# A change to a kernel

A Trainium2 kernel in Tile. Each change is traced through the code before it is run; then its result is given, and at the end why.

## The inputs

From the reference program:

~~~python
D_MODEL = 2048
BATCH = 1
SEQ = 256
DEPTH = 1
MIX_WIDTH = D_MODEL
POOL_WIDTH = MIX_WIDTH // 2
POOL_WINDOWS = (2, 4, 8, 16)
POOL_GROUP = POOL_WIDTH // len(POOL_WINDOWS)
ATTN_WIDTH = MIX_WIDTH - POOL_WIDTH
HEAD_DIM = 128
N_HEADS = ATTN_WIDTH // HEAD_DIM
DILATED_PATTERNS = ((128, 1), (512, 4), (2048, 16))
MAX_WINDOW = max(w for w, _ in DILATED_PATTERNS)
Q_BLOCK = 128
IN_WIDTH = POOL_WIDTH + 3 * ATTN_WIDTH
D_FF = 4 * D_MODEL
NORM_EPS = 1e-6
kernel_name = "hybrid_pool_dilated_attn_block"
_drawn_inputs = setup_inputs
def setup_inputs(seed: int = 0) -> dict:
    key = jax.random.key(seed)
    ks = jax.random.split(key, 12)
    f32 = jnp.float32
    x = jax.random.normal(ks[0], (BATCH, SEQ, D_MODEL), f32)
    norm_mix_g = 1.0 + 0.05 * jax.random.normal(ks[1], (DEPTH, D_MODEL), f32)
    w_in = jax.random.normal(ks[2], (DEPTH, D_MODEL, IN_WIDTH), f32) * D_MODEL ** -0.5
    pool_w = jax.random.normal(ks[3], (DEPTH, len(POOL_WINDOWS), POOL_GROUP, POOL_GROUP), f32) * POOL_GROUP ** -0.5
    pool_scale = 1.0 + 0.1 * jax.random.normal(ks[4], (DEPTH, POOL_WIDTH), f32)
    pool_out_norm_g = 1.0 + 0.05 * jax.random.normal(ks[5], (DEPTH, POOL_WIDTH), f32)
    attn_out_norm_g = 1.0 + 0.05 * jax.random.normal(ks[6], (DEPTH, ATTN_WIDTH), f32)
    w_out = jax.random.normal(ks[7], (DEPTH, MIX_WIDTH, D_MODEL), f32) * MIX_WIDTH ** -0.5
    norm_mlp_g = 1.0 + 0.05 * jax.random.normal(ks[8], (DEPTH, D_MODEL), f32)
    w_up = jax.random.normal(ks[9], (DEPTH, D_MODEL, D_FF), f32) * D_MODEL ** -0.5
    w_down = jax.random.normal(ks[10], (DEPTH, D_FF, D_MODEL), f32) * D_FF ** -0.5
    norm_final_g = 1.0 + 0.05 * jax.random.normal(ks[11], (D_MODEL,), f32)
    return {"x": x, "norm_mix_g": norm_mix_g, "w_in": w_in, "pool_w": pool_w,
            "pool_scale": pool_scale, "pool_out_norm_g": pool_out_norm_g,
            "attn_out_norm_g": attn_out_norm_g, "w_out": w_out, "norm_mlp_g": norm_mlp_g,
            "w_up": w_up, "w_down": w_down, "norm_final_g": norm_final_g}
def setup_inputs(seed=0):
    import zlib
    import numpy as np
    out = dict(_drawn_inputs(seed))
    spreads = {}
    factors = {}
    for name, (base, spread) in spreads.items():
        noise = np.random.default_rng([zlib.crc32(name.encode()), seed]).standard_normal(out[name].shape)
        drawn = base * np.exp(spread * noise) if base else spread * noise
        out[name] = __import__('jax').numpy.asarray(drawn.astype(out[name].dtype))
    for name, factor in factors.items():
        out[name] = (out[name] * factor).astype(out[name].dtype)
    return out
~~~

## The kernel

This version passes the check below.

~~~python
from contextlib import ExitStack
import concourse.bass as bass
import concourse.tile as tile
from concourse import mybir
from concourse._compat import with_exitstack
F32 = mybir.dt.float32
F32R = mybir.dt.float32r
AF = mybir.ActivationFunctionType
OP = mybir.AluOpType
AX = mybir.AxisListType
P = 128
S = 256
TT = S // P
D = 2048
KT = D // P
POOL = 1024
HD = 128
GROUPS = 4
GW = POOL // GROUPS
DFF = 8192
CA = 512
CB = 256
EPS = 1e-6
SCALE = HD ** -0.5
AHEAD = 4
RAW_AHEAD = 3
@with_exitstack
def hybrid_block(ctx: ExitStack, tc: tile.TileContext, xT, x, w_v, w_qkp, w_out, w_up, w_down,
                 pool_w, pool_scale, g_mix, g_cat, g_mlp, g_final, ident_in, negdist_in, lncount_in, out):
    nc = tc.nc
    ctx.enter_context(tc.manual_schedule())
    const = ctx.enter_context(tc.tile_pool(name="const", bufs=1))
    big = ctx.enter_context(tc.tile_pool(name="big", bufs=1))
    wraw = ctx.enter_context(tc.tile_pool(name="wraw", bufs=RAW_AHEAD + 1))
    wsplit = ctx.enter_context(tc.tile_pool(name="wsplit", bufs=AHEAD + 1))
    work = ctx.enter_context(tc.tile_pool(name="work", bufs=2))
    small = ctx.enter_context(tc.tile_pool(name="small", bufs=2))
    ps_acc = ctx.enter_context(tc.tile_pool(name="ps_acc", bufs=2, space=bass.MemoryType.PSUM))
    ps_tp = ctx.enter_context(tc.tile_pool(name="ps_tp", bufs=2, space=bass.MemoryType.PSUM))
    ps_at = ctx.enter_context(tc.tile_pool(name="ps_at", bufs=1, space=bass.MemoryType.PSUM))
    st = {}
    warm = const.tile([P, 1], F32, name="warm")
    nc.vector.memset(warm, 1.0)
    nc.scalar.activation(warm, warm, AF.Sqrt)
    gmix = const.tile([P, KT], F32, name="gmix")
    nc.scalar.dma_start(gmix, g_mix)
    h_op = big.tile([P, KT, 2, S], F32R, name="h_op", tag="setA")
    x_in = big.tile([P, 2, KT * S], F32, name="x_in", tag="setB")
    xt = x_in[:, 0].rearrange("p (k s) -> p k s", k=KT)
    xrows = x_in[:, 1].rearrange("p (t d) -> p t d", t=TT)
    def put(op, kt, src, gain):
        nc.scalar.activation(op[:, kt, 0], src, AF.Copy, scale=gain)
        nc.vector.scalar_tensor_tensor(op[:, kt, 1], src, gain, op[:, kt, 0].bitcast(F32),
                                       op0=OP.mult, op1=OP.subtract)
    def rsqrt_mean(ssq, n, name):
        m = small.tile([P, TT], F32, name=name + "_m", tag="rs_m")
        nc.vector.tensor_scalar(m, ssq, 1.0 / n, EPS, op0=OP.mult, op1=OP.add)
        s = small.tile([P, TT], F32, name=name + "_s", tag="rs_s")
        nc.scalar.activation(s, m, AF.Sqrt)
        r0 = small.tile([P, TT], F32, name=name + "_r0", tag="rs_r0")
        nc.vector.reciprocal(r0, s)
        t = small.tile([P, TT], F32, name=name + "_t", tag="rs_t")
        nc.vector.tensor_tensor(t, r0, r0, op=OP.mult)
        nc.vector.tensor_tensor(t, t, m, op=OP.mult)
        nc.vector.tensor_scalar(t, t, -0.5, 1.5, op0=OP.mult, op1=OP.add)
        r = const.tile([P, TT], F32, name=name)
        nc.vector.tensor_tensor(r, r0, t, op=OP.mult)
        return r
    order = []
    raws, splits, accs, tasks = {}, {}, {}, {}
    def load(t, pieces=1):
        if t >= len(order):
            return
        raws[t] = wraw.tile([P, 2048], F32, name="raw")
        n = 2048 // pieces
        for i in range(pieces):
            nc.sync.dma_start(raws[t][:, i * n:(i + 1) * n], order[t]["w"][:, i * n:(i + 1) * n])
    def split(s, pieces=1):
        t, half = divmod(s, 2)
        if t >= len(order):
            return
        src = raws[t][:, half * 1024:(half + 1) * 1024]
        hi = wsplit.tile([P, 1024], F32R, name="w_hi")
        lo = wsplit.tile([P, 1024], F32R, name="w_lo")
        splits[s] = (hi, lo)
        n = 1024 // pieces
        for i in range(pieces):
            c = slice(i * n, (i + 1) * n)
            nc.scalar.activation(hi[:, c], src[:, c], AF.Copy)
            nc.vector.tensor_tensor(lo[:, c], src[:, c], hi[:, c].bitcast(F32), op=OP.subtract)
    def products(s):
        t, half = divmod(s, 2)
        o = order[t]
        if half == 0 and o["first"]:
            accs[o["key"]] = ps_acc.tile([P, 2, 512], F32, name="acc")
        acc = accs[o["key"]]
        op = o["operand"]()
        hi, lo = splits.pop(s)
        kts = o["kts"]
        kts = kts[half * len(kts) // 2:(half + 1) * len(kts) // 2]
        for i, kt in enumerate(kts):
            first = o["first"] and half == 0 and i == 0
            last = o["last"] and half == 1 and i == len(kts) - 1
            if o["form"] == "A":
                c = slice(i * CA, (i + 1) * CA)
                for tt in range(TT):
                    q = slice(tt * P, (tt + 1) * P)
                    nc.tensor.matmul(acc[:, tt], op[:, kt, 0, q], hi[:, c], start=first, stop=False)
                    nc.tensor.matmul(acc[:, tt], op[:, kt, 0, q], lo[:, c], start=False, stop=False)
                    nc.tensor.matmul(acc[:, tt], op[:, kt, 1, q], hi[:, c], start=False, stop=last)
            else:
                for b in range(2):
                    c = slice(i * CB + b * P, i * CB + (b + 1) * P)
                    nc.tensor.matmul(acc[:, b], hi[:, c], op[:, kt].rearrange("p a s -> p (a s)"),
                                     start=first, stop=False)
                    nc.tensor.matmul(acc[:, b, S:], lo[:, c], op[:, kt, 0], start=False, stop=last)
    def add_a(w, key, kqs, operand, end):
        for n, kq in enumerate(kqs):
            order.append(dict(form="A", w=w(kq), kts=[kq * 4 + i for i in range(4)], key=key, first=n == 0,
                              last=n == len(kqs) - 1, operand=operand, end=end if n == len(kqs) - 1 else None))
    def add_b(w, key, operand, end):
        for n in range(2):
            order.append(dict(form="B", w=w(n), kts=[n * 8 + i for i in range(8)], key=key, first=n == 0,
                              last=n == 1, operand=operand, end=end if n == 1 else None))
    def at(step, f, *a):
        tasks.setdefault(step, []).append((f, a))
    def joined(key):
        acc = accs.pop(key)
        cross = work.tile([P, 2, S], F32, name="cross", tag="cross")
        nc.scalar.activation(cross, acc[:, :, S:], AF.Copy)
        z = work.tile([P, 2, S], F32, name="z", tag="z")
        nc.vector.tensor_tensor(z, acc[:, :, :S], cross, op=OP.add)
        return z
    def stat_x(tt):
        if tt == 0:
            st["ssx"] = const.tile([P, TT], F32, name="ssx")
        t = xrows[:, tt]
        nc.scalar.activation(t, t, AF.Square, accum_out=st["ssx"][:, tt:tt + 1])
    def norm_x():
        st["rx"] = rsqrt_mean(st["ssx"], D, "rx")
    def spread_rx():
        p = ps_tp.tile([P, S], F32, name="tp")
        for tt in range(TT):
            nc.tensor.transpose(p[:, tt * P:(tt + 1) * P], st["rx"][:, tt:tt + 1].to_broadcast([P, P]), ident)
        st["rrow"] = const.tile([P, S], F32, name="rrow")
        nc.vector.tensor_copy(st["rrow"], p)
    def scaled(key):
        z = joined(key)
        nc.vector.tensor_tensor(z, z, st["rrow"][:, None, :].to_broadcast([P, 2, S]), op=OP.mult)
        return z
    def evac_qk(step, key):
        z = scaled(key)
        t = work.tile([P, 2, 2, S], F32R, name=key[0] + "T", tag=key[0] + "T", bufs=2 if key[0] == "q" else 1)
        st[key] = t
        nc.scalar.activation(t[:, :, 0], z, AF.Copy)
        nc.vector.tensor_tensor(t[:, :, 1], z, t[:, :, 0].bitcast(F32), op=OP.subtract)
        if key[0] == "k":
            for i in range(2):
                h = key[1] * 2 + i
                b = step + 2 + 3 * i
                at(b, scores, h)
                at(b + 3, turn_p, h)
                at(b + 5, weigh, h)
            if key[1] == 3:
                at(step + 11, square_sums, "attn")
    def evac_v(step, key):
        acc = accs.pop(key)
        t = big.tile([P, TT, 2, CA], F32R, name="v_parts", tag="v%d" % key[1])
        st[key] = t
        for tt in range(TT):
            r = st["rx"][:, tt:tt + 1]
            nc.scalar.activation(t[:, tt, 0], acc[:, tt], AF.Copy, scale=r)
            nc.vector.scalar_tensor_tensor(t[:, tt, 1], acc[:, tt], r, t[:, tt, 0].bitcast(F32),
                                           op0=OP.mult, op1=OP.subtract)
    def scores(h):
        q, k = st["q", h // 2][:, h % 2], st["k", h // 2][:, h % 2]
        bias = work.tile([P, 384], F32, name="bias", tag="bias", bufs=1)
        nc.vector.scalar_tensor_tensor(bias, negdist, 2.0 ** -(h + 1), lncount, op0=OP.mult, op1=OP.add)
        p = ps_at.tile([P, 384], F32, name="sc", tag="sc")
        for qs, n, c in ((slice(P, 2 * P), S, slice(0, S)), (slice(0, P), P, slice(S, S + P))):
            nc.tensor.matmul(p[:, c], q[:, 0, qs], k[:, 0, :n], start=True, stop=False)
            nc.tensor.matmul(p[:, c], q[:, 0, qs], k[:, 1, :n], start=False, stop=False)
            nc.tensor.matmul(p[:, c], q[:, 1, qs], k[:, 0, :n], start=False, stop=True)
        s = work.tile([P, 384], F32, name="s", tag="s", bufs=1)
        nc.vector.scalar_tensor_tensor(s, p, SCALE, bias, op0=OP.mult, op1=OP.add)
        m = small.tile([P, TT], F32, name="m", tag="m")
        nc.vector.tensor_reduce(m[:, 1:2], s[:, :S], axis=AX.X, op=OP.max, negate=True)
        nc.vector.tensor_reduce(m[:, 0:1], s[:, S:], axis=AX.X, op=OP.max, negate=True)
        den = small.tile([P, TT], F32, name="den", tag="den")
        e = work.tile([P, 384], F32, name="e", tag="e")
        nc.scalar.activation(e[:, :S], s[:, :S], AF.Exp, bias=m[:, 1:2], accum_out=den[:, 1:2])
        nc.scalar.activation(e[:, S:], s[:, S:], AF.Exp, bias=m[:, 0:1], accum_out=den[:, 0:1])
        rden = small.tile([P, TT], F32, name="rden", tag="rden")
        nc.vector.reciprocal(rden, den)
        nc.vector.tensor_scalar(e[:, :S], e[:, :S], rden[:, 1:2], None, op0=OP.mult)
        nc.vector.tensor_scalar(e[:, S:], e[:, S:], rden[:, 0:1], None, op0=OP.mult)
        st["e", h] = e
    def turn_p(h):
        e = st.pop(("e", h))
        p = ps_tp.tile([P, 384], F32, name="tp")
        for to, of in ((0, 2), (1, 0), (2, 1)):
            nc.tensor.transpose(p[:, to * P:(to + 1) * P], e[:, of * P:(of + 1) * P], ident)
        eT = work.tile([P, 2, 384], F32R, name="eT", tag="eT", bufs=1)
        nc.scalar.activation(eT[:, 0], p, AF.Copy)
        nc.vector.tensor_tensor(eT[:, 1], p, eT[:, 0].bitcast(F32), op=OP.subtract)
        st["eT", h] = eT
    def weigh(h):
        eT = st.pop(("eT", h))
        v = st["v", h // 4]
        c = slice(h % 4 * HD, (h % 4 + 1) * HD)
        p = ps_at.tile([P, S], F32, name="pv", tag="pv")
        for kt, o, e in ((0, slice(0, S), slice(0, S)), (1, slice(P, S), slice(S, S + P))):
            nc.tensor.matmul(p[:, o], v[:, kt, 0, c], eT[:, 0, e], start=kt == 0, stop=False)
            nc.tensor.matmul(p[:, o], v[:, kt, 0, c], eT[:, 1, e], start=False, stop=False)
            nc.tensor.matmul(p[:, o], v[:, kt, 1, c], eT[:, 0, e], start=False, stop=kt == 1)
        put(y_op(), 8 + h, p, gcat[:, 8 + h:9 + h])
        squares("attn", p, 1.0, h == 0)
    def y_op():
        if "y" not in st:
            st["y"] = big.tile([P, KT, 2, S], F32R, name="y_op", tag="setB")
        return st["y"]
    def squares(name, src, scale, first):
        if first:
            st["sq", name] = const.tile([P, S], F32, name="sq_" + name)
            nc.scalar.activation(st["sq", name], src, AF.Square, scale=scale)
        else:
            t = work.tile([P, S], F32, name="sqt", tag="sqt", bufs=1)
            nc.scalar.activation(t, src, AF.Square, scale=scale)
            nc.gpsimd.tensor_tensor(st["sq", name], st["sq", name], t, op=OP.add)
    def square_sums(name):
        p = ps_tp.tile([P, TT], F32, name="tp")
        for tt in range(TT):
            nc.tensor.matmul(p[:, tt:tt + 1], st["sq", name][:, tt * P:(tt + 1) * P], ones, start=True, stop=True)
        st["r", name] = rsqrt_mean(p, POOL, "r_" + name)
    def evac_pool(step, key):
        g = key[1]
        a = u = scaled(key)
        w = 1
        for n in range(g + 1):
            b = work.tile([P, 2, S], F32, name="win", tag="cross")
            nc.vector.tensor_tensor(b[:, :, w:], a[:, :, w:], a[:, :, :S - w], op=OP.add)
            nc.vector.tensor_copy(b[:, :, :w], a[:, :, :w])
            a, w = b, 2 * w
        nc.vector.tensor_tensor(a[:, :, :w], a[:, :, :w], rpos[:, None, :w].to_broadcast([P, 2, w]), op=OP.mult)
        nc.vector.tensor_scalar(a[:, :, w:], a[:, :, w:], 1.0 / w, None, op0=OP.mult)
        nc.vector.tensor_tensor(a, a, u, op=OP.subtract)
        d = work.tile([P, 2, 2, S], F32R, name="d", tag="qT")
        nc.scalar.activation(d[:, :, 0], a, AF.Copy)
        nc.vector.tensor_tensor(d[:, :, 1], a, d[:, :, 0].bitcast(F32), op=OP.subtract)
        def mix():
            p = ps_at.tile([P, 2, S], F32, name="sc", tag="sc")
            for b in range(2):
                for k in range(2):
                    c = slice((g * 2 + k) * GW + b * P, (g * 2 + k) * GW + (b + 1) * P)
                    w_hi, w_lo = (part[:, c] for part in st["pw"])
                    nc.tensor.matmul(p[:, b], w_hi, d[:, k, 0], start=k == 0, stop=False)
                    nc.tensor.matmul(p[:, b], w_hi, d[:, k, 1], start=False, stop=False)
                    nc.tensor.matmul(p[:, b], w_lo, d[:, k, 0], start=False, stop=k == 1)
            for b in range(2):
                n = g * 2 + b
                put(y_op(), n, p[:, b], gpool[:, n:n + 1])
                squares("pool", p[:, b], psc[:, n:n + 1], n == 0)
        at(step + 4, mix)
        if g == GROUPS - 1:
            at(step + 7, square_sums, "pool")
    def h_operand():
        return h_op
    def pair(kind, n, base, f):
        add_b(lambda i: w_qkp[base + n, i], (kind, n), h_operand, f)
    for half in range(2):
        add_a(lambda kq, half=half: w_v[half, kq], ("v", half), range(4), h_operand, evac_v)
        for n in (2 * half, 2 * half + 1):
            pair("q", n, 4, evac_qk)
            pair("k", n, 8, evac_qk)
    for n in range(GROUPS):
        pair("p", n, 0, evac_pool)
    def load_rows():
        st["xr"] = [big.tile([P, D], F32, name="xr", tag="v%d" % tt) for tt in range(TT)]
        for tt in range(TT):
            nc.sync.dma_start(st["xr"][tt], x[tt * P:(tt + 1) * P, :])
    def evac_out(step, key):
        name, c = key
        acc = accs.pop(key)
        xr = st["xr"]
        cols = slice(c * CA, (c + 1) * CA)
        for tt in range(TT):
            nc.vector.scalar_tensor_tensor(xr[tt][:, cols], acc[:, tt], st["r", name][:, tt:tt + 1], xr[tt][:, cols],
                                           op0=OP.mult, op1=OP.add)
        if name == "attn":
            return
        if c == 0:
            st["x1"] = big.tile([P, KT, 2, S], F32R, name="x1_op", tag="setA")
        x1 = st["x1"]
        def turn(i):
            p = ps_tp.tile([P, 2, S], F32, name="tp")
            for b in range(2):
                k = c * 4 + 2 * i + b
                for tt in range(TT):
                    nc.tensor.transpose(p[:, b, tt * P:(tt + 1) * P], xr[tt][:, k * P:(k + 1) * P], ident)
            for b in range(2):
                k = c * 4 + 2 * i + b
                put(x1, k, p[:, b], gmlp[:, k:k + 1])
        at(step + 1, turn, 0)
        at(step + 1, turn, 1)
        at(step + 2, row_squares, "ss1", c)
        if c == 3:
            at(step + 6, norm_x1)
    def row_squares(name, c):
        if name not in st:
            st[name] = const.tile([P, TT, 4], F32, name=name)
        for tt in range(TT):
            junk = work.tile([P, CA], F32, name="junk", tag="cross")
            nc.scalar.activation(junk, st["xr"][tt][:, c * CA:(c + 1) * CA], AF.Square,
                                 accum_out=st[name][:, tt, c:c + 1])
    def row_norm(name):
        ss = small.tile([P, TT], F32, name=name + "_t", tag="ssf")
        nc.vector.tensor_reduce(ss, st[name], axis=AX.X, op=OP.add)
        return rsqrt_mean(ss, D, name + "_r")
    def norm_x1():
        r = row_norm("ss1")
        st["r1sq"] = const.tile([P, TT], F32, name="r1sq")
        nc.vector.tensor_tensor(st["r1sq"], r, r, op=OP.mult)
    n_in = 2 * len(order)
    for name, kqs in (("attn", (2, 3)), ("pool", (0, 1))):
        for c in range(4):
            add_a(lambda kq, c=c: w_out[c, kq], (name, c), kqs, y_op, evac_out)
    def evac_up(step, key):
        b, c = key[1:]
        if c == 0:
            st["act", b] = big.tile([P, KT, 2, S], F32R, name="act", tag="setB")
        act = st["act", b]
        z = joined(key)
        nc.vector.scalar_tensor_tensor(z, z, 0.0, z, op0=OP.max, op1=OP.mult)
        k = slice(2 * c, 2 * c + 2)
        nc.scalar.activation(act[:, k, 0], z, AF.Copy)
        nc.vector.tensor_tensor(act[:, k, 1], z, act[:, k, 0].bitcast(F32), op=OP.subtract)
    def evac_down(step, key):
        b, c = key[1:]
        acc = accs.pop(key)
        xr = st["xr"]
        cols = slice(c * CA, (c + 1) * CA)
        for tt in range(TT):
            nc.vector.scalar_tensor_tensor(xr[tt][:, cols], acc[:, tt], st["r1sq"][:, tt:tt + 1], xr[tt][:, cols],
                                           op0=OP.mult, op1=OP.add)
        if b == 3:
            row_squares("ss2", c)
            for tt in range(TT):
                nc.vector.tensor_tensor(xr[tt][:, cols], xr[tt][:, cols], st["gfin"][:, cols], op=OP.mult)
    for b in range(4):
        for c in range(8):
            add_b(lambda i, b=b, c=c: w_up[b * 8 + c, i], ("u", b, c), lambda: st["x1"], evac_up)
        for c in range(4):
            add_a(lambda kq, b=b, c=c: w_down[b, c, kq], ("d", b, c), range(4), lambda b=b: st["act", b], evac_down)
    def load_xT(k0, n):
        nc.sync.dma_start(xt[:, k0:k0 + n], xT[:, k0:k0 + n, :])
    def load_x(tt):
        nc.sync.dma_start(xrows[:, tt], x[tt * P:(tt + 1) * P, :])
    def put_xT(k0, n):
        for k in range(k0, k0 + n):
            put(h_op, k, xt[:, k], gmix[:, k:k + 1])
    load_xT(0, 2)
    load(0, pieces=4)
    load_xT(2, 2)
    load_xT(4, 4)
    load(1, pieces=2)
    load_xT(8, 4)
    load(2)
    load_xT(12, 4)
    load(3)
    load_x(0)
    put_xT(0, 1)
    split(0, pieces=2)
    put_xT(1, 3)
    split(1, pieces=2)
    put_xT(4, 4)
    split(2)
    split(3)
    put_xT(8, 4)
    at(0, put_xT, 12, 4)
    at(0, load_x, 1)
    at(3, stat_x, 0)
    at(5, stat_x, 1)
    at(5, norm_x)
    at(10, spread_rx)
    ident = const.tile([P, P], F32, name="ident")
    nc.gpsimd.dma_start(ident, ident_in)
    gcat = const.tile([P, KT], F32, name="gcat")
    nc.gpsimd.dma_start(gcat, g_cat)
    gmlp = const.tile([P, KT], F32, name="gmlp")
    nc.gpsimd.dma_start(gmlp, g_mlp)
    psc = const.tile([P, 8], F32, name="psc")
    nc.gpsimd.dma_start(psc, pool_scale)
    negdist = const.tile([P, 384], F32, name="negdist")
    nc.gpsimd.dma_start(negdist, negdist_in)
    lncount = const.tile([P, 384], F32, name="lncount")
    nc.gpsimd.dma_start(lncount, lncount_in)
    ones = const.tile([P, 1], F32, name="ones")
    nc.gpsimd.memset(ones, 1.0)
    rpos = const.tile([P, 16], F32, name="rpos")
    for n in range(16):
        nc.gpsimd.memset(rpos[:, n:n + 1], 1.0 / (n + 1))
    gpool = const.tile([P, 8], F32, name="gpool")
    nc.gpsimd.tensor_tensor(gpool, gcat[:, :8], psc, op=OP.mult)
    def load_pool_w():
        st["pw_raw"] = wraw.tile([P, 2048], F32, name="raw")
        nc.sync.dma_start(st["pw_raw"], pool_w)
    def split_pool_w():
        hi = big.tile([P, 2048], F32R, name="pw_hi", tag="late0")
        lo = big.tile([P, 2048], F32R, name="pw_lo", tag="late1")
        st["pw"] = hi, lo
        raw = st["pw_raw"]
        nc.scalar.activation(hi, raw, AF.Copy)
        nc.vector.tensor_tensor(lo, raw, hi.bitcast(F32), op=OP.subtract)
    def load_final():
        st["gfin"] = big.tile([P, D], F32, name="gfin", tag="late0")
        nc.gpsimd.dma_start(st["gfin"], g_final.to_broadcast([P, D]))
    at(30, load_pool_w)
    at(36, split_pool_w)
    at(n_in - 2, load_rows)
    at(n_in + 60, load_final)
    n_steps = 2 * len(order)
    for s in range(n_steps):
        split(s + AHEAD)
        if s % 2 == 0:
            load(s // 2 + RAW_AHEAD + 1)
        products(s)
        t, half = divmod(s, 2)
        if half == 1 and order[t]["end"]:
            order[t]["end"](s, order[t]["key"])
        for f, a in tasks.pop(s, ()):
            f(*a)
    for s in sorted(tasks):
        for f, a in tasks[s]:
            f(*a)
    xr = st["xr"]
    rf = row_norm("ss2")
    o = big.tile([P, D], F32, name="o", tag="late1")
    for tt in range(TT):
        for i in range(2):
            cols = slice(i * (D // 2), (i + 1) * (D // 2))
            dst = o[:, cols] if tt == 0 else xr[tt][:, cols]
            if i:
                nc.scalar.activation(dst, xr[tt][:, cols], AF.Copy, scale=rf[:, tt:tt + 1])
            else:
                nc.vector.tensor_scalar(dst, xr[tt][:, cols], rf[:, tt:tt + 1], None, op0=OP.mult)
            nc.sync.dma_start(out[tt * P:(tt + 1) * P, cols], dst)
def kernel(x, norm_mix_g, w_in, pool_w, pool_scale, pool_out_norm_g, attn_out_norm_g, w_out, norm_mlp_g,
           w_up, w_down, norm_final_g):
    import numpy as np
    import concourse.bacc as bacc
    from concourse.bass_utils import run_bass_kernel_spmd
    def tiles(w, k, c):
        rows, cols = w.shape
        return np.ascontiguousarray(
            w.reshape(rows // D, KT // k, k, P, cols // c, c).transpose(0, 4, 1, 3, 2, 5)
        ).reshape(rows // D, cols // c, KT // k, P, k * c)
    def columns(g):
        return np.ascontiguousarray(g.reshape(-1, P).T)
    i = np.arange(P)[:, None]
    dist = np.concatenate([P + i - np.arange(S)[None], i - np.arange(P)[None]], axis=1)
    count = (dist <= 128) * 1 + (dist % 4 == 0) + (dist % 16 == 0)
    count = np.where(dist >= 0, count, 0)
    lncount = np.where(count > 0, np.log(np.maximum(count, 1)), -1e30).astype(np.float32)
    x2 = np.asarray(x).reshape(S, D)
    w_in2 = np.asarray(w_in)[0]
    arrays = {
        "xT": np.ascontiguousarray(x2.T.reshape(KT, P, S).transpose(1, 0, 2)),
        "x": np.ascontiguousarray(x2),
        "w_v": tiles(w_in2[:, 3072:], 4, CA)[0],
        "w_qkp": tiles(w_in2[:, :3072], 8, CB)[0],
        "w_out": tiles(np.asarray(w_out)[0], 4, CA)[0],
        "w_up": tiles(np.asarray(w_up)[0], 8, CB)[0],
        "w_down": tiles(np.asarray(w_down)[0], 4, CA),
        "pool_w": np.ascontiguousarray(
            np.asarray(pool_w)[0].reshape(GROUPS, 2, P, GW).transpose(2, 0, 1, 3)).reshape(P, GROUPS * 2 * GW),
        "pool_scale": columns(np.asarray(pool_scale)[0]),
        "g_mix": columns(np.asarray(norm_mix_g)[0]),
        "g_cat": columns(np.concatenate([np.asarray(pool_out_norm_g)[0], np.asarray(attn_out_norm_g)[0]])),
        "g_mlp": columns(np.asarray(norm_mlp_g)[0]),
        "g_final": np.ascontiguousarray(np.asarray(norm_final_g).reshape(1, D)),
        "ident_in": np.eye(P, dtype=np.float32),
        "negdist_in": (-dist).astype(np.float32),
        "lncount_in": lncount,
    }
    nc = bacc.Bacc("TRN2", target_bir_lowering=False, num_devices=1)
    args = {n: nc.dram_tensor(n + "_dram", a.shape, mybir.dt.from_np(a.dtype), kind="ExternalInput").ap()
            for n, a in arrays.items()}
    out = nc.dram_tensor("out_dram", (S, D), F32, kind="ExternalOutput").ap()
    with tile.TileContext(nc) as tc:
        hybrid_block(tc, out=out, **args)
    r = run_bass_kernel_spmd(nc, [{n + "_dram": a for n, a in arrays.items()}], core_ids=[0])
    return r.results[0]["out_dram"].reshape(1, S, D)
~~~

## The check

Each version is built for the chip and then run in the instruction-level simulator with its race detector on. The run must end, and the outputs must be finite and agree with the reference within bounds. A version can fail by a data race, a semaphore race, a deadlock, NaN or inf, wrong values, a read of memory that it has not written, or a refusal by the build. The simulator fills memory that was never written with NaN and refuses most reads of bytes that still belong to an earlier tile. Tile gives a tile its slot at its first write; tiles of one tag take their slots in the order in which the code first writes them, while other ready work may be reordered; a deadlock over slots is found when the kernel is built. The race detector takes semaphore waits and drains, with what follows from them, as order. Queue order serves between TensorE's matmuls and transposes, except in the row-tile case below; on another engine it does not order a compute instruction's write after an earlier compute instruction's read, whatever the distance. It also counts as data races, when nothing orders them, two engines on one PSUM bank and 32-partition quadrant, reads included; two matmuls from different row tiles of one tiling mode into one bank and quadrant; and two Pool instructions in which different Q7 cores both read or both write the same 16 partitions, the cores being counted from each operand's start partition. A wait on an engine's compute instruction covers its earlier compute instructions. Most reads of SBUF or PSUM bytes last written under another tensor's name are refused, padding included.

## Change 1, to the kernel above

~~~diff
--- before.py
+++ after.py
@@ -138,6 +138,8 @@
         nc.scalar.activation(t, t, AF.Square, accum_out=st["ssx"][:, tt:tt + 1])
     def norm_x():
         st["rx"] = rsqrt_mean(st["ssx"], D, "rx")
+        st["rq"] = const.tile([P, TT], F32, name="rq")
+        nc.vector.tensor_scalar(st["rq"], st["rx"], SCALE, None, op0=OP.mult)
     def spread_rx():
         p = ps_tp.tile([P, S], F32, name="tp")
         for tt in range(TT):
@@ -149,7 +151,7 @@
         nc.vector.tensor_tensor(z, z, st["rrow"][:, None, :].to_broadcast([P, 2, S]), op=OP.mult)
         return z
     def evac_qk(step, key):
-        z = scaled(key)
+        z = scaled(key) if key[0] == "k" else joined(key)
         t = work.tile([P, 2, 2, S], F32R, name=key[0] + "T", tag=key[0] + "T", bufs=2 if key[0] == "q" else 1)
         st[key] = t
         nc.scalar.activation(t[:, :, 0], z, AF.Copy)
@@ -182,7 +184,9 @@
             nc.tensor.matmul(p[:, c], q[:, 0, qs], k[:, 1, :n], start=False, stop=False)
             nc.tensor.matmul(p[:, c], q[:, 1, qs], k[:, 0, :n], start=False, stop=True)
         s = work.tile([P, 384], F32, name="s", tag="s", bufs=1)
-        nc.vector.scalar_tensor_tensor(s, p, SCALE, bias, op0=OP.mult, op1=OP.add)
+        for tt, c in ((1, slice(0, S)), (0, slice(S, S + P))):
+            nc.vector.scalar_tensor_tensor(s[:, c], p[:, c], st["rq"][:, tt:tt + 1], bias[:, c],
+                                           op0=OP.mult, op1=OP.add)
         m = small.tile([P, TT], F32, name="m", tag="m")
         nc.vector.tensor_reduce(m[:, 1:2], s[:, :S], axis=AX.X, op=OP.max, negate=True)
         nc.vector.tensor_reduce(m[:, 0:1], s[:, S:], axis=AX.X, op=OP.max, negate=True)
@@ -265,15 +269,13 @@
             at(step + 7, square_sums, "pool")
     def h_operand():
         return h_op
-    def pair(kind, n, base, f):
-        add_b(lambda i: w_qkp[base + n, i], (kind, n), h_operand, f)
-    for half in range(2):
-        add_a(lambda kq, half=half: w_v[half, kq], ("v", half), range(4), h_operand, evac_v)
-        for n in (2 * half, 2 * half + 1):
-            pair("q", n, 4, evac_qk)
-            pair("k", n, 8, evac_qk)
-    for n in range(GROUPS):
-        pair("p", n, 0, evac_pool)
+    for kind, n in (("v", 0), ("q", 0), ("k", 0), ("p", 0), ("q", 1), ("k", 1), ("p", 1), ("v", 1),
+                    ("p", 2), ("q", 2), ("k", 2), ("p", 3), ("q", 3), ("k", 3)):
+        if kind == "v":
+            add_a(lambda kq, n=n: w_v[n, kq], ("v", n), range(4), h_operand, evac_v)
+        else:
+            base, f = {"p": (0, evac_pool), "q": (4, evac_qk), "k": (8, evac_qk)}[kind]
+            add_b(lambda i, n=base + n: w_qkp[n, i], (kind, n), h_operand, f)
     def load_rows():
         st["xr"] = [big.tile([P, D], F32, name="xr", tag="v%d" % tt) for tt in range(TT)]
         for tt in range(TT):
@@ -286,7 +288,7 @@
         for tt in range(TT):
             nc.vector.scalar_tensor_tensor(xr[tt][:, cols], acc[:, tt], st["r", name][:, tt:tt + 1], xr[tt][:, cols],
                                            op0=OP.mult, op1=OP.add)
-        if name == "attn":
+        if name == "pool":
             return
         if c == 0:
             st["x1"] = big.tile([P, KT, 2, S], F32R, name="x1_op", tag="setA")
@@ -321,7 +323,7 @@
         st["r1sq"] = const.tile([P, TT], F32, name="r1sq")
         nc.vector.tensor_tensor(st["r1sq"], r, r, op=OP.mult)
     n_in = 2 * len(order)
-    for name, kqs in (("attn", (2, 3)), ("pool", (0, 1))):
+    for name, kqs in (("pool", (0, 1)), ("attn", (2, 3))):
         for c in range(4):
             add_a(lambda kq, c=c: w_out[c, kq], (name, c), kqs, y_op, evac_out)
     def evac_up(step, key):
@@ -404,18 +406,20 @@
     def load_pool_w():
         st["pw_raw"] = wraw.tile([P, 2048], F32, name="raw")
         nc.sync.dma_start(st["pw_raw"], pool_w)
-    def split_pool_w():
-        hi = big.tile([P, 2048], F32R, name="pw_hi", tag="late0")
-        lo = big.tile([P, 2048], F32R, name="pw_lo", tag="late1")
-        st["pw"] = hi, lo
-        raw = st["pw_raw"]
-        nc.scalar.activation(hi, raw, AF.Copy)
-        nc.vector.tensor_tensor(lo, raw, hi.bitcast(F32), op=OP.subtract)
+    def split_pool_w(half):
+        if half == 0:
+            st["pw"] = (big.tile([P, 2048], F32R, name="pw_hi", tag="late0"),
+                        big.tile([P, 2048], F32R, name="pw_lo", tag="late1"))
+        c = slice(half * 1024, (half + 1) * 1024)
+        hi, lo = (part[:, c] for part in st["pw"])
+        nc.scalar.activation(hi, st["pw_raw"][:, c], AF.Copy)
+        nc.vector.tensor_tensor(lo, st["pw_raw"][:, c], hi.bitcast(F32), op=OP.subtract)
     def load_final():
         st["gfin"] = big.tile([P, D], F32, name="gfin", tag="late0")
         nc.gpsimd.dma_start(st["gfin"], g_final.to_broadcast([P, D]))
-    at(30, load_pool_w)
-    at(36, split_pool_w)
+    at(8, load_pool_w)
+    at(14, split_pool_w, 0)
+    at(16, split_pool_w, 1)
     at(n_in - 2, load_rows)
     at(n_in + 60, load_final)
     n_steps = 2 * len(order)
~~~

### Trace

1. The diff, hunk by hunk.
 - `norm_x` gains a const tile `rq`, [128,2], written on VectorE.
 - `evac_qk` uses `joined` instead of `scaled` for q.
 - `scores` splits one `scalar_tensor_tensor` into two, with `rq` as pointer scalar.
 - The input projections are reordered, touching tags qT, kT, v0, v1, sc, pv and cross, and the step numbers of tasks.
 - `evac_out` returns early for "pool", and the output projection runs pool first, then attn.
 - `split_pool_w` is halved. The load moves to step 8 and the splits to 14 and 16, touching tags raw, late0 and late1.
 - `at(n_in - 2, load_rows)` is unchanged.

2. Step numbers. A tile takes two steps; v has four tiles, the others two. v0 is steps 0-7, q0 8-11, k0 12-15, p0 16-19, q1 20-23, k1 24-27, p1 28-31, v1 32-39, p2 40-43, q2 44-47, k2 48-51, p3 52-55, q3 56-59, k3 60-63. The sum is 32 tiles, so `n_in` is 64, as before. Each evacuation falls on its last step.

3. Who writes `rq` before its first read? `norm_x` runs at step 5, after `stat_x` 1 in the same step's list. The first `scores` is at 15+2 = 17. `rx` is [128,2] with token tt*128+p on partition p. Columns 0:256 of `p` hold queries 128-255, scaled by column 1; columns 256:384 hold queries 0-127, scaled by column 0. K keeps its `rrow` factor (`spread_rx` at 10, first k evacuation at 15), and q's factor times SCALE is applied by row. The algebra matches. Operands are one PSUM tensor, one SBUF tensor and an fp32 pointer scalar, all starting at partition 0, so they are legal.

4. Tag qT, two slots. First writes: q0 11, d0 19, q1 23, d1 31, d2 43, q2 47, d3 55, q3 59. Last reads: q0 20, d0 23, q1 32, d1 35, d2 47, q2 56. Each slot's next holder follows its previous holder's last read: q1 at 23 after 20, d1 at 31 after 23, d2 at 43 after 32, q2 at 47 after 35. At step 55 d3 follows d2's mix at 47, and q3 at 59 follows q2's read at 56. Tag kT, one slot: writes at 15, 27, 51, 63 and last reads at 20, 32, 56. No reversal here.

5. Tag raw, four slots. `load_pool_w` runs at step 8 after load(8); then load(9) at 10, load(10) at 12, load(11) at 14, load(12) at 16. Does load(12), issued before `split_pool_w(1)` in step 16, need the slot that this split still reads? raw9 was last read by split(19) in step 15, so a slot is free by then. Even with strict rotation, the sync queue would wait for a ScalarE and VectorE split that needs no raw12, since raw12 is first read by split(24) in step 20. Engine queues alone give no cycle.

6. The pool parts. `st["pw"]` is complete at 16 and first read by mix at 19+4 = 23. The last mix is at 55+4 = 59, and `gfin` takes late0 at 124. Pool `square_sums` is at 62, before its first evacuation at 67. For attn, k3's evacuation at 63 places `square_sums` at 74; attn output products start at 80 and evacuate first at 83. Weigh h7 writes y part 15 at 73, before 80. Those orders hold.

7. Tag v1, one slot (`big` has bufs=1). It is written by `evac_v` at step 39 as `v_parts`. `weigh` reads `st["v", h // 4]`, so heads 4 to 7 read it. k2 at 51 gives weigh at 58 and 61. k3 at 63 gives scores h6 65, turn 68, weigh 70, and scores h7 68, turn 71, weigh 73. The old order had k3 at 47 and its last weigh at 57. The next holder is `big.tile([P, D], F32, name="xr", tag="v%d" % tt)`, first written by `load_rows` at 64-2 = 62. Does the DMA into `xr[1]` come before the last readers of `v_parts` in the code? It does, by 8 and 11 steps. Tile makes it wait for the slot's release, so stale bytes are not read; the release depends on weigh h7.

8. What stands between step 62 and weigh h7? The VectorE stream at step 67 holds `evac_out` for ("pool", 0), whose `scalar_tensor_tensor` reads and writes `xr[tt][:, cols]`; for tt=1 it waits for the `xr[1]` DMA. Scores h7, at step 68, has its VectorE instructions behind that. The Trainium skill's PSUM page says the VectorE queue is strict FIFO. So evac_out waits for the DMA, the DMA for weigh h7, weigh h7 for turn h7 and scores h7, and scores h7 for VectorE to pass evac_out. That is a cycle.

9. A second cycle through the sync queue. load(35) is issued at step 62 before the tasks; load(36) at step 64 stands behind the blocked `xr[1]` DMA. split(72) at step 68 needs raw36, and products(72) stands on TensorE before weigh h7 at 73. This stream also cannot advance. Could scheduling move scores and weigh forward? The kernel enters `manual_schedule()`, and escape would require moving several engines' work past blocked instructions. xr[0] is unaffected, since v0's last reader is weigh h3 at 37.

10. Weighing. The query scaling, qT rotation and raw slots come out clean. The early `load_rows` against `v_parts` in tag v1 closes a cycle on VectorE and another through the sync queue, independent of timing. The forecast is a deadlock over slots, most likely reported when the kernel is built.

Verdict before the run: it deadlocks (chance of passing: 6 in 100).

### Result

The version deadlocked.

~~~text
DeadlockException: Deadlock detected!
Tile xr_1979 (needed by I-1981, InstDMACopy from kernel.py::282) is waiting for a slot of tag 'v1' of pool 'big' (bufs=1); all of that tag's slots are held by v_parts_1288.
If the tiles on a line above must be live at the same time, raise bufs= for their tag or give some of them another tag.
  line 493, in kernel: with tile.TileContext(nc) as tc:
~~~

## Trying a fix

Steps 7 to 9 found it: `xr_1979` is `xr[1]`, and `v_parts_1288` holds `v1` until step 73. A repair needs 8 KiB free by step 62: `late1` is, after the mix at 59. `o` can take `v1` at the end.

~~~diff
--- before.py
+++ after.py
@@ -278,5 +278,5 @@
             add_b(lambda i, n=base + n: w_qkp[n, i], (kind, n), h_operand, f)
     def load_rows():
-        st["xr"] = [big.tile([P, D], F32, name="xr", tag="v%d" % tt) for tt in range(TT)]
+        st["xr"] = [big.tile([P, D], F32, name="xr", tag=("v0", "late1")[tt]) for tt in range(TT)]
         for tt in range(TT):
             nc.sync.dma_start(st["xr"][tt], x[tt * P:(tt + 1) * P, :])
@@ -439,5 +439,5 @@
     xr = st["xr"]
     rf = row_norm("ss2")
-    o = big.tile([P, D], F32, name="o", tag="late1")
+    o = big.tile([P, D], F32, name="o", tag="v1")
     for tt in range(TT):
         for i in range(2):
~~~

The `xr[1]` DMA then waits only for the mix at step 59, which needs nothing issued after step 62, so both cycles open. All four tags hold 8 KiB per partition, so the space total is unchanged. `o` is written after the last weigh, and `gfin` keeps `late0`. The remaining risk is a second fault in the reordered steps; the rotations of qT, raw and the PSUM tags recount cleanly. Chance of passing: 90 in 100.

The patched version passed the check.

The run confirms that taking `xr[1]` out of `v1` removes the deadlock that the build found; the patched version was not run on a chip. The patch cures the fault and keeps the whole change, including `at(8, load_pool_w)`; the `xr[1]` DMA waits for the last mix in place of the last weigh. It gives up little: `late1` now stays with `xr[1]` to the end, while `o` reuses `v1`. The two retagged lines were tested only together.

## Why change 1 failed

The deciding rule is that a tile in a tag with one slot can be written only after the last use of the slot's holder, and that use must not depend on the waiting write, on an instruction that waits for it, or on work queued behind either. The message gives the one slot and its holder; strict order on VectorE is from the Trainium skill's PSUM page. Which of the traced waits the build met is not shown.

In the passing kernel k3 ended at 47 and the last weigh was at 57, before `load_rows` at 62.

On a chip. The build stops while the instructions are being ordered, so no program exists and nothing reaches a chip.

The trace in hindsight. Steps 7 to 9 decided it, and they hold. The result settles step 9's question whether scheduling could move scores and weigh forward: the build found the deadlock. Step 5's conclusion on the pool weights is borne out as well: the patched version still loads them at step 8 and passes.

To carry over. When projections are reordered so that a consumer ends later, recompute the last read of every slot's holder and compare it with the fixed step of the next holder's first write, here 73 against `n_in - 2` = 62. A last read that comes later in the code is a deadlock only if it depends on that write or on work held up behind it.
